# A change to a kernel

A Trainium2 kernel in raw Bass. Each change is traced through the code before it is run; then its result is given, and at the end why.

## The inputs

From the reference program:

~~~python
D_MODEL = 2048
BATCH = 1
SEQ = 256
DEPTH = 1
DEC_BATCH = 8
DEC_SEQ = 8
PAST_LEN = 2048
PAGE_SIZE = 128
MIX_WIDTH = D_MODEL // 2
RWKV_HEAD_DIM = 64
RWKV_HEADS = MIX_WIDTH // RWKV_HEAD_DIM
DECAY_RANK = 64
AAA_RANK = 64
GATE_RANK = 128
SGU_CHUNK = 128
SGU_GROUPS = 8
SGU_GROUP_DIM = MIX_WIDTH // SGU_GROUPS
XATTN_HEADS = 4
XATTN_HEAD_DIM = MIX_WIDTH // XATTN_HEADS
MEM_LEN = 256
N_BRANCH = 3
D_FF = 11 * D_MODEL // 4
CONV_WIDTH = 3
RMS_EPS = 1e-6
LN_EPS = 1e-5
GN_EPS = 64e-5
N_SHIFT = 3 * MIX_WIDTH + DECAY_RANK + AAA_RANK + GATE_RANK
N_IN = N_SHIFT + 2 * MIX_WIDTH + MIX_WIDTH + N_BRANCH * D_MODEL
kernel_name = 'rwkv7_sgu_memxattn_gated_hybrid_step'
_drawn_inputs = setup_inputs
def setup_inputs(seed: int = 0) -> dict:
    key = jax.random.key(seed)
    ks = iter(jax.random.split(key, 48))
    f32 = jnp.float32
    L, D, W, F2 = DEPTH, D_MODEL, MIX_WIDTH, 2 * D_FF
    nrm = lambda shape, s: jax.random.normal(next(ks), shape, f32) * s
    gain = lambda shape: 1.0 + nrm(shape, 0.05)
    return {
        'x_prompt': nrm((BATCH, SEQ, D), 1.0),
        'x_sample': nrm((DEC_BATCH, DEC_SEQ, D), 1.0),
        'mem_prompt': nrm((BATCH, MEM_LEN, D), 1.0),
        'state_wkv': nrm((L, DEC_BATCH, RWKV_HEADS, RWKV_HEAD_DIM, RWKV_HEAD_DIM), 0.3),
        'state_shift': nrm((L, DEC_BATCH, N_SHIFT), 1.0),
        'cache_mem_k': nrm((L, DEC_BATCH, MEM_LEN, XATTN_HEADS, XATTN_HEAD_DIM), 1.0),
        'cache_mem_v': nrm((L, DEC_BATCH, MEM_LEN, XATTN_HEADS, XATTN_HEAD_DIM), 1.0),
        'state_ffn_conv': nrm((L, DEC_BATCH, CONV_WIDTH - 1, F2), 1.0),
        'g_pre_mix': gain((L, D)),
        'w_in': nrm((L, D, N_IN), D ** -0.5),
        'mu_shift': jax.random.uniform(next(ks), (L, N_SHIFT), f32),
        'w0': jax.random.uniform(next(ks), (L, W), f32, -5.0, -0.5),
        'w_decay': nrm((L, DECAY_RANK, W), DECAY_RANK ** -0.5),
        'a0': nrm((L, W), 0.5),
        'w_aaa': nrm((L, AAA_RANK, W), AAA_RANK ** -0.5),
        'w_gate': nrm((L, GATE_RANK, W), GATE_RANK ** -0.5),
        'k_k': 0.85 + nrm((L, W), 0.05),
        'k_a': gain((L, W)),
        'r_k': nrm((L, RWKV_HEADS, RWKV_HEAD_DIM), 0.1),
        'lnx_w': gain((L, W)),
        'lnx_b': nrm((L, W), 0.02),
        'sgu_g': gain((L, W)),
        'sgu_b': nrm((L, W), 0.02),
        'w_s': nrm((L, SGU_GROUPS, SGU_CHUNK, SGU_CHUNK), SGU_CHUNK ** -0.5),
        'b_s': 1.0 + nrm((L, SGU_GROUPS, SGU_CHUNK), 0.1),
        'g_mem': gain((L, D)),
        'w_mem_k': nrm((L, D, W), D ** -0.5),
        'w_mem_v': nrm((L, D, W), D ** -0.5),
        'w_branch': nrm((L, N_BRANCH, W, D), W ** -0.5),
        'w_out': nrm((L, D, D), D ** -0.5),
        'g_post_mix': gain((L, D)),
        'g_pre_ffn': gain((L, D)),
        'w_up': nrm((L, D, F2), D ** -0.5),
        'conv_w': nrm((L, CONV_WIDTH, F2), CONV_WIDTH ** -0.5),
        'conv_b': nrm((L, F2), 0.02),
        'w_down': nrm((L, D_FF, D), D_FF ** -0.5),
        'g_post_ffn': gain((L, D)),
    }
def setup_inputs(seed=0):
    import zlib
    import numpy as np
    out = dict(_drawn_inputs(seed))
    spreads = {}
    factors = {'lnx_b': 6.371, 'sgu_b': 2.835, 'conv_b': 3.433}
    for name, (base, spread) in spreads.items():
        noise = np.random.default_rng([zlib.crc32(name.encode()), seed]).standard_normal(out[name].shape)
        drawn = base * np.exp(spread * noise) if base else spread * noise
        out[name] = __import__('jax').numpy.asarray(drawn.astype(out[name].dtype))
    for name, factor in factors.items():
        out[name] = (out[name] * factor).astype(out[name].dtype)
    return out
~~~

## The kernel

This version passes the check below. Parts that the changes do not touch are left out, as marked.

~~~python
from contextlib import ExitStack, contextmanager
import concourse.bass as bass
from concourse import mybir
F32 = mybir.dt.float32
F32R = mybir.dt.float32r
ALU = mybir.AluOpType
ACT = mybir.ActivationFunctionType
AX_X = mybir.AxisListType.X
ds = bass.ds
P = 128
D = 2048
KD = D // P
TP, NB, TB = 256, 8, 8
TS = NB * TB
T = TP + TS
W = D // 2
KW = W // P
# ... lines 18 to 20 left out
KSH = NSH // P
# ... lines 22 to 27 left out
DFF = 11 * D // 4
# ... lines 29 to 33 left out
RMS_EPS, LN_EPS, GN_EPS = 1e-6, 1e-5, 64e-5
# ... lines 35 to 41 left out
T_OUT, T_FFN = 154, 170
PARTS_FFN = 2 * U_FFN
PARAMS = [("g_pre_mix", D), ("mu_shift", NSH), ("w0", W), ("a0", W), ("k_k", W), ("k_a", W), ("r_k", W),
          ("lnx_w", W), ("lnx_b", W), ("sgu_g", W), ("sgu_b", W), ("g_mem", D), ("g_post_mix", D),
          ("g_pre_ffn", D), ("g_post_ffn", D), ("conv_w", 3 * F2), ("conv_b", F2)]
COL = {}
_at = 0
for _name, _n in PARAMS:
    COL[_name] = _at
    _at += _n // P
NPRM = _at
class Prog:
# ... lines 54 to 59 left out
    def do(self, ins, name=None):
        name = name or self.own
        ins.then_inc(self.sem(name), 1)
        self.n[name] = self.n.get(name, 0) + 1
        self.eng.wait_ge(self.sem(name), self.value(name))
    @contextmanager
    def loop(self, start, end, per):
        with self.eng.Fori(start, end) as i:
            first = {m: self.n.get(m, 0) for m in per}
            self.k, self.i = dict(per), i
            for m in per:
                self.n[m] = first[m] - per[m] * start
# ... lines 72 to 76 left out
        for m in per:
            self.n[m] = first[m] + per[m] * (end - start)
def hybrid_step(nc, A, O):
    ctx = ExitStack()
    with ctx:
        sems = {}
        def S(name):
            if name not in sems:
                sems[name] = ctx.enter_context(nc.semaphore(name))
            return sems[name]
# ... lines 87 to 91 left out
        ah = sb("ah", [P, KD, T], F32R)
        al_ = sb("al", [P, KD, T], F32R)
        bh = sb("bh", [P, KW, T], F32R)
        bl = sb("bl", [P, KW, T], F32R)
        mix = sb("mix", [P, KD, T])
        rwr = sb("rw", [P, KSH * T + 256])
        rw = rwr[:, 0:KSH * T].rearrange("p (k t) -> p k t", k=KSH)
        qr = sb("q", [P, KW * XT_])
        q = qr[:, :].rearrange("p (k t) -> p k t", k=KW)
        wk = sb("work", [P, 5120])
        zz = sb("small", [P, 1664])
        prm = sb("prm", [P, NPRM])
        ident = sb("ident", [P, P])
        ones = sb("ones", [P, P])
# ... lines 106 to 113 left out
        bank = [ctx.enter_context(nc.psum_tensor(f"bank{i}", [P, 512], F32)) for i in range(8)]
        mixf = mix[:, :, :].rearrange("p k t -> p (k t)")
        rep8 = zz[0:NB, 1300:1364]
        gs = zz[:, 0:2 * T].rearrange("p (c t) -> p c t", c=2)
        def mslot(n):
            return mixf[:, T * n:T * (n + 1)]
        def wslot(n):
            return wk[:, T * n:T * (n + 1)]
        def c5(ap):
            return ap.rearrange("p (c t) -> p c t", c=NC)
        def pcol(name, j, n=1):
            c = COL[name] + j
            return prm[:, c:c + n] if isinstance(c, int) else prm[:, ds(c, n)]
# ... lines 127 to 140 left out
        def load_unit(sp, src, c, k=0, i=0):
# ... lines 142 to 148 left out
            sp.dma_start(raw[c % 2][:, :].rearrange("p (k n) -> p k n", n=src.shape[2]), src)\
# ... lines 150 to 153 left out
        def hi_unit(act, c, k=0, i=0, pk=None):
# ... lines 155 to 157 left out
            pe_left(act, c, k, i, 2 * k if pk is None else pk)
            act.activation(hi[c % NS][:, :], raw[c % 2][:, :], ACT.Copy).then_inc(S("hi_done"), 1)
        def lo_unit(dve, c, k=0, i=0, pk=None):
            if c >= U_END:
                return
            dve.wait_ge(S("hi_done"), lin(c + 1, k, i))
            pe_left(dve, c, k, i, 2 * k if pk is None else pk)
            dve.tensor_tensor(lo[c % NS][:, :], raw[c % 2][:, :], hi[c % NS][:, :], ALU.subtract)\
               .then_inc(S("lo_done"), 1)
        def bank_free(pe, t, k=0, i=0):
            if t >= 4:
                pe.wait_ge(S(f"tile_out{t % 4}"), lin(t // 4, k // 4, i))
        def three(pe, out, a_hi, a_lo, b_hi, b_lo, first, last):
            pe.matmul(out, a_hi, b_hi, start=first, stop=False)
            pe.matmul(out, a_hi, b_lo, start=False, stop=False)
            return pe.matmul(out, a_lo, b_hi, start=False, stop=last)
        def pe_group_steps(pe, u, t, xh, xl, units, uk=0, tk=0, i=0, chunks=None):
            for h in range(units):
                pe.wait_ge(S("lo_done"), lin(u + h + 1, uk, i))
                s = (u + h) % NS
                for c in range(2):
# ... lines 179 to 185 stand in the diff
                                     xh[:, 8 * h + k, :], xl[:, 8 * h + k, :], h + k == 0, h == units - 1 and k == 7)
                        if k == 7:
                            last.then_inc(S("parts"), 1)
                        if k % 2:
                            yield
        def pe_group(*args):
            for _ in pe_group_steps(*args):
                pass
        def tile_ready(eng, u, pk=0, i=0, part=2):
            eng.wait_ge(S("parts"), lin(parts_of(u) if part == 2 else parts_of(u) - 2 + part, pk, i))
        def kv(w, k0, n0, nk=8, nn=256):
            return w.rearrange("(kt p) n -> p kt n", p=P)[:, k0:k0 + nk, ds(n0, nn) if not isinstance(n0, int) else slice(n0, n0 + nn)]
        x_tok = [wk[:, 896:896 + D], wk[:, 896 + D:896 + 2 * D], qr[0:TS, 0:D]]
        mem_tok = [rwr[:, 0:D], rwr[:, D:2 * D]]
        mkv_stage = [rwr[:, 2 * D + 512 * j:2 * D + 512 * j + 512] for j in range(4)]
        shift_t = zz[:, 1400:1608].rearrange("p (b k) -> p b k", b=NB)
        last_t = rwr[:, KSH * T:KSH * T + 234]
        sh_stage = rwr[:, KSH * T:KSH * T + 256]
        keep_mu = sb("keep_mu", [P, KSH])
        ss, rs = zz[:, 220:225], zz[:, 225:230]
# ... lines 206 to 208 left out
        def pool_constants(pool, pp):
            def full(ap, v):
                pp.do(pool.memset(ap, v))
            def keep(ap, op, base, pattern, cm, fill=0.0, name=None):
                pp.do(pool.affine_select(out=ap, in_=ap, compare_op=op, fill=fill, base=base, pattern=pattern,
                                         channel_multiplier=cm), name)
            full(ident[:, :], 0.0)
            keep(ident[:, :], ALU.not_equal, 0, [[-1, P]], 1, 1.0)
            full(ones[:, :], 1.0)
# ... lines 218 to 228 left out
            for h in range(2):
                r = slice(64 * h, 64 * h + 64)
# ... lines 231 to 254 left out
        def sp_parameters_and_x(sp):
            row = 0
            for name, n in PARAMS:
                src = A[name].rearrange("(r p) -> r p", p=P)
                k, at = n // P, 0
                while at < k:
                    m = min(k - at, P - row % P)
                    c = 128 * (row // P)
                    sp.dma_start(wk[row % P:row % P + m, c:c + 128], src[at:at + m, :]).then_inc(S("par_in"), 16)
# ... lines 264 to 266 left out
            sp.dma_start(wk[:, 640:768], shift[0:P, :]).then_inc(S("par_in"), 16)
            sp.dma_start(wk[0:80, 768:896], shift[P:208, :]).then_inc(S("par_in"), 16)
# ... lines 269 to 277 left out
        def entry_act(act, aa):
            for k in range(2):
# ... lines 280 to 282 left out
                aa.do(act.activation(mixf[:, 0:D], mem_tok[k], ACT.Square, accum_out=ss[:, k:k + 1]), "sum_mem" if k else None)
            act.wait_ge(S("ms_ready"), 1)
            aa.do(act.activation(rs[:, 0:2], ss[:, 0:2], ACT.Sqrt), "rms_ready")
            act.wait_ge(S("entry_ps"), 2)
            aa.do(act.activation(prm[:, 0:512], bank[4][:, :], ACT.Copy))
            aa.do(act.activation(prm[:, 512:NPRM], bank[5][:, 0:NPRM - 512], ACT.Copy))
            aa.do(act.activation(zz[:, 1400:1608], bank[5][:, 128:336], ACT.Copy), "prm_ready")
            for k in range(8):
                act.wait_ge(S("mem_g"), k + 1)
                aa.do(act.activation(ah[:, 2 * k:2 * k + 2, 0:MEM], memg(k), ACT.Copy), "mem_hi")
        def memg(k):
            return mixf[:, 512 * (k % 2):512 * (k % 2) + 512].rearrange("p (a t) -> p a t", a=2)
        def entry_dve(dve, vv):
            vv.do(dve.memset(ss, 1.0), "rs_zero")
            dve.wait_ge(S("sum_mem"), 1)
            vv.do(dve.tensor_scalar(ss[:, 0:2], ss[:, 0:2], 1.0 / D, RMS_EPS, ALU.mult, ALU.add), "ms_ready")
            dve.wait_ge(S("rms_ready"), 1)
            vv.do(dve.reciprocal(rs[:, 0:2], rs[:, 0:2]))
# ... lines 301 to 303 left out
            vv.do(dve.tensor_scalar(keep_mu[:, :], prm[:, COL["mu_shift"]:COL["mu_shift"] + KSH], -1.0, 1.0, ALU.mult, ALU.add))
            vv.do(dve.tensor_scalar(half_b[:, :], prm[:, COL["w0"]:COL["w0"] + 2 * KW + 1], 0.5, None, ALU.mult))
            dve.wait_ge(S("consts"), 1)
            vv.do(dve.tensor_tensor(m_id[:, :], ident[:, 0:64], ident[:, 64:128], ALU.add))
            for k in range(9):
                if k < 8:
                    dve.wait_ge(S("entry_ps"), 3 + k)
                    g = bc(pcol("g_mem", 2 * k, 2), MEM)
                    vv.do(dve.tensor_tensor(memg(k), bank[4 + k % 4][:, :].rearrange("p (a t) -> p a t", a=2), g, ALU.mult), "mem_g")
                if k:
                    n = k - 1
                    dve.wait_ge(S("mem_hi"), n + 1)
                    vv.do(dve.tensor_tensor(al_[:, 2 * n:2 * n + 2, 0:MEM], memg(n), ah[:, 2 * n:2 * n + 2, 0:MEM], ALU.subtract),
# ... lines 317 to 319 left out
        def entry_pe(pe):
            pe.wait_ge(S("consts"), 1)
            pe.wait_ge(S("par_in"), 16 * n_par)
            for j in range(4):
                last = pe.transpose(bank[4][:, 128 * j:128 * j + 128], wk[:, 128 * j:128 * j + 128], ident[:, :])
            last.then_inc(S("entry_ps"), 1)
            m = NPRM - 512
            pe.transpose(bank[5][:, 0:m], wk[0:m, 512:640], ident[0:m, 0:m])
            pe.transpose(bank[5][:, 128:256], wk[:, 640:768], ident[:, :])
            pe.transpose(bank[5][:, 256:336], wk[0:80, 768:896], ident[0:80, 0:80]).then_inc(S("entry_ps"), 1)
            pe.wait_ge(S("tok_normed"), 2)
            for k in range(8):
# ... lines 332 to 335 left out
                for a in range(2):
                    for t in range(2):
                        last = pe.transpose(bank[4 + k % 4][:, 256 * a + 128 * t:256 * a + 128 * t + 128],
                                            mem_tok[t][:, 128 * (2 * k + a):128 * (2 * k + a) + 128], ident[:, :])
                last.then_inc(S("entry_ps"), 1)
        def x_transposes(pe, toks, k, out):
            for t in range(3):
                m = TS if t == 2 else P
                last = pe.transpose(out[:, 128 * t:128 * t + m], toks[t][:, 128 * k:128 * k + 128], ident[0:m, 0:m])
            return last
        def mem_pe(pe):
            pe.wait_ge(S("mem_lo"), 8)
            for u in range(16):
                g, s = u // 4, u % NS
                if 7 <= u < 15:
                    for k in (2 * (u - 7), 2 * (u - 7) + 1):
# ... lines 352 to 355 left out
                        x_transposes(pe, x_tok, k, bank[4 + k % 4]).then_inc(S("entry_ps"), 1)
# ... lines 357 to 367 left out
        def mem_act(act, aa):
            for u in range(16):
# ... lines 370 to 376 left out
                if u % 4 == 3:
                    for t in range(2 * (u // 4), 2 * (u // 4) + 2):
# ... lines 379 to 383 left out
                        act.activation(mkv_stage[t % 4], bank[t % 4][:, :], ACT.Copy).then_inc(S(f"tile_out{t % 4}"), 1)
# ... lines 385 to 407 left out
        def mem_pool(pool):
            for t in range(8):
                pool.wait_ge(S(f"tile_out{t % 4}"), t // 4 + 1)
# ... lines 411 to 414 left out
        def split_x_act(act, aa):
            act.wait_ge(S("x_g"), KD)
# ... lines 417 to 463 left out
        def beside_act(act):
            def unit(n):
                hi_unit(act, U_W + n + 2)
            def group(g):
                for c in range(2):
                    b = (T_W + 2 * g + c) % 4
                    tile_ready(act, U_W + 2 * g + 1, part=c + 1)
                    if g < 4:
                        act.activation(q[:, 2 * g + c, 0:T], bank[b][:, 0:T], ACT.Copy).then_inc(S(f"tile_out{b}"), 1)
# ... lines 473 to 482 left out
        def beside_dve(dve):
            def unit(n):
                lo_unit(dve, U_W + n + 2)
            def group(g):
                for c in range(2) if g >= 4 else ():
# ... lines 488 to 496 left out
                    dve.scalar_tensor_tensor(out=s8[:, :, 0], in0=p8[:, :, 0], scalar=keep_mu[:, k:k + 1], in1=s8[:, :, 0],
                                             op0=ALU.mult, op1=ALU.add).then_inc(S(f"tile_out{b}"), 1)
# ... lines 499 to 514 left out
        sq = qr[:, 2316:2636]
# ... lines 516 to 542 left out
        def wkv_pool(pool, pp):
# ... lines 544 to 560 left out
            for j in range(KW):
# ... lines 562 to 570 left out
                for h in range(2):
                    src = s_out.rearrange("v (b h k) -> v b h k", b=NB, h=2)[:, :, h, :]
                    pool.dma_start(O["wkv_s"][:, 2 * j + h].rearrange("b v k -> v b k"), src).then_inc(S("state_stored"), 16)
# ... lines 574 to 593 left out
        def prepare_k(dve, vv, j, first=False):
# ... lines 595 to 616 left out
        def wkv_start_dve(dve, vv, beside):
            for t in range(4):
                dve.wait_ge(S(f"tile_out{t}"), (T_RW + 8) // 4)
# ... lines 620 to 639 left out
            for t in range(4):
                dve.wait_ge(S(f"tile_out{t}"), 14 if t >= 2 else 15)
# ... lines 642 to 766 left out
        def prepare_act(act, aa, j, ps=None, beside=None):
# ... lines 768 to 820 left out
        def shift_pe(pe):
            pe.wait_ge(S("rw_part"), KSH)
            pe.transpose(bank[4][:, 0:128], last_t[:, 0:128], ident[:, :])
            pe.transpose(bank[4][0:106, 128:256], last_t[:, 128:234], ident[:, :]).then_inc(S("last_ps"), 1)
        def wkv_start_pe(pe, steps):
# ... lines 826 to 836 left out
            pe.matmul(pbank("ssq")[:, 0:T], blk[:, :], sq, start=True, stop=True).then_inc(S("wkv_ps"), 1)
            products(ALL_W)
            pe.wait_ge(S("low_out"), 2)
        def wkv_pe(pe, n):
            u, t = U_BR[n], T_BR[n]
            for i in range(4 * n, 4 * n + 4):
# ... lines 843 to 878 left out
                def end(ins):
                    ins.then_inc(S("wkv_ps"), 1)
# ... lines 881 to 1012 left out
        def guv_pe(pe):
# ... lines 1014 to 1019 left out
            pe.matmul(bank[4][:, 0:T], ones[:, :], v_mu, start=True, stop=True).then_inc(S("sgu_ps"), 1)
            loop(3, 4)
        def guv_act(act, aa):
            def group(k, g, dst, at, i):
                for h in range(2):
                    hi_unit(act, U_GUQ + 2 * g + 2 + h, k, i)
                for c in range(2):
# ... lines 1027 to 1029 left out
                    act.activation(o, bank[t % 4][:, 0:T], ACT.Gelu_apprx_tanh).then_inc(S(f"tile_out{t % 4}"), 1)
# ... lines 1031 to 1041 left out
        def guv_dve(dve, vv):
# ... lines 1043 to 1046 left out
            for t in range(4):
                dve.wait_ge(S(f"tile_out{t}"), (T_GUQ + 8) // 4)
# ... lines 1049 to 1064 left out
        v_mu, v_rs = zz[:, 640:960], zz[:, 960:1280]
        bs_row = rw[0:1, 16:24, :]
        def sgu_pool(pool):
# ... lines 1068 to 1070 left out
            pool.dma_start(O["sgu_v"], vtok[0:TS, 2, :]).then_inc(S("sguv_stored"), 16)
        def sgu_dve(dve, vv, beside):
            for t in range(4):
                dve.wait_ge(S(f"tile_out{t}"), T_W // 4)
# ... lines 1075 to 1122 left out
        def sgu_pe(pe, steps):
            def end(ins):
                ins.then_inc(S("sgu_ps"), 1)
# ... lines 1126 to 1176 left out
        def attn_pool(pool):
            def load(b, dst, cache, mem, sem):
                src = A[cache][b].rearrange("(m p) h d -> p m (h d)", p=P) if b < NB else O[mem].rearrange("(m p) c -> p m c", p=P)
                pool.dma_start(dst, src).then_inc(S(sem), 16)
# ... lines 1181 to 1193 left out
            for n, src in enumerate((bh, bl)):
                pool.dma_start(A["sgu_parts"][n], src[:, :, :].rearrange("p k t -> p (k t)")).then_inc(S("sgu_away"), 16)
# ... lines 1196 to 1211 left out
        def attn_dve(dve, vv, beside):
# ... lines 1213 to 1215 left out
            for t in range(4):
                dve.wait_ge(S(f"tile_out{t}"), T_RW // 4)
# ... lines 1218 to 1287 left out
        def attn_pe(pe, steps):
            def end(ins):
                ins.then_inc(S("at_ps"), 1)
# ... lines 1291 to 1293 left out
            def keys(b, f):
# ... lines 1295 to 1301 left out
                for a in range(2):
                    for m in range(2):
                        c = 128 * (2 * f + a)
                        last = pe.transpose(bank[KT_BANK[f]][:, 256 * a + 128 * m:256 * a + 128 * m + 128], (kb if b else vb)[:, m, c:c + 128], ident[:, :])
                end(last)
            def turn_p(n, nv):
                pe.wait_ge(S("p_ready"), n + 1)
                pe.wait_ge(S("at_v"), nv)
                for m in range(2):
                    last = pe.transpose(bank[5][:, 128 * m:128 * m + 128], pr_[:, 128 * m:128 * m + 128], ident[:, :])
# ... lines 1312 to 1318 left out
            for b in range(NB):
# ... lines 1320 to 1350 left out
                for d in range(2):
                    last = pe.transpose(bank[5][:, 128 * d:128 * d + 128], o_tok[:, 128 * d:128 * d + 128], ident[:, :])
# ... lines 1353 to 1367 left out
            for n in range(8):
# ... lines 1369 to 1371 left out
                products(f"pp{n}")
# ... lines 1373 to 1381 left out
        def split_heads_act(act, aa, h):
            act.wait_ge(S("at_v"), 3 * NB + 4 * h + 4)
            act.wait_ge(S("sgu_away"), 32)
            aa.do(act.activation(bh[:, 2 * h:2 * h + 2, :], q[:, 2 * h:2 * h + 2, 0:T], ACT.Copy), "heads_hi")
# ... lines 1386 to 1389 left out
        def low_act(act, aa):
            act.wait_ge(S("heads_lo"), 1)
            for c in range(2):
                act.wait_ge(S(f"tile_out{(T_RW + c) % 4}"), (T_RW + c) // 4 + 1)
            aa.do(act.activation(wa_in[0:64, :], rw[0:64, 24, 0:T], ACT.Tanh), "sig_g")
            aa.do(act.activation(wa_in[64:128, :], rw[64:128, 24, 0:T], ACT.Copy), "sig_g")
            aa.do(act.activation(sg, rw[:, 25, 0:T], ACT.Tanh, scale=0.5), "sig_g")
        def branch_act_unit(act, j, i):
            hi_unit(act, U_BR[0] + j + 2, 6, i)
            if j % 3 == 1:
                for c in range(2):
# ... lines 1401 to 1403 left out
                    act.activation(gs[:, c, :], bank[t % 4][:, 0:T], ACT.Tanh, scale=0.5).then_inc(S(f"tile_out{t % 4}"), 1)
        def add_branch(dve, vv, n, g, c, i):
            tg = T_BR[0] + 4 * g + c
            tb = tg + 2
            dve.wait_ge(S(f"tile_out{tg % 4}"), 2 * i + tg // 4 + 1)
            tile_ready(dve, U_BR[0] + 3 * g + 2, 12, i, c + 1)
            gate = gs[:, c, :]
            dve.scalar_tensor_tensor(out=gate, in0=gate, scalar=1.0, in1=bank[tb % 4][:, 0:T],
                                     op0=ALU.add, op1=ALU.mult).then_inc(S(f"tile_out{tb % 4}"), 1)
            dve.wait_ge(S(f"tile_out{tb % 4}"), 2 * i + tb // 4 + 1)
            m = mix[:, ds(4 * i - 16 * n + 2 * g + c, 1), :].rearrange("p k t -> p (k t)")
            vv.do(dve.tensor_tensor(m, m, gate, ALU.add), "gate_free")
        def branch_pe(pe):
            with pe.Fori(8, 12) as i:
                for g in range(2):
                    pe_group(pe, U_BR[0] + 3 * g, T_BR[0] + 4 * g, ah, al_, 2, 6, 8, i)
                    pe.wait_ge(S("bl_ready"), 2)
                    pe_group(pe, U_BR[0] + 3 * g + 2, T_BR[0] + 4 * g + 2, bh, bl, 1, 6, 8, i)
        def branch_act(act, aa):
            tile_ready(act, U_BR[2] - 1)
            act.wait_ge(S("gated_out"), KW + 1)
            aa.do(act.activation(bh[:, :, :], rw[:, 0:KW, 0:T], ACT.Copy), "bh_ready")
# ... lines 1426 to 1436 left out
                        add_branch(dve, vv, 2, g, c, i)
        mo = wk[:, 0:5120].rearrange("p (k t) -> p k t", k=KD)
        red, rstd = zz[:, 640:960], zz[:, 960:1280]
        def square_act(act, n, src, k=0, i=0):
            act.wait_ge(S("squares_added"), lin(n + (3 if n >= KD else 1), k, i))
            act.activation(gs[:, n % 2, :], src, ACT.Square).then_inc(S("tile_squares"), 1)
        def add_squares_dve(dve, n, k=0, i=0):
            dve.wait_ge(S("tile_squares"), lin(n + 1, k, i))
            dve.wait_ge(S("squares_added"), lin(n + (4 if n >= KD else 2), k, i))
            dve.tensor_tensor(red, red, gs[:, n % 2, :], ALU.add).then_inc(S("squares_added"), 1)
        def start_squares_dve(dve, before):
            for n in range(2):
                dve.memset(red, 0.0).then_inc(S("squares_added"), 1)
                dve.wait_ge(S("squares_added"), before + n + 1)
        def out_pe(pe):
            with pe.Fori(0, 4) as i:
                for g in range(2):
                    pe_group(pe, U_OUT + 2 * g, T_OUT + 2 * g, ah, al_, 2, 4, 4, i, None if g else "mx_lo")
        def out_act(act, aa):
            tile_ready(act, U_OUT - 2)
# ... lines 1457 to 1462 stand in the diff
                        hi_unit(act, U_OUT + 2 * g + 2 + h, 4, i)
                    for c in range(2):
                        t = T_OUT + 2 * g + c
# ... lines 1466 to 1472 stand in the diff
                vv.do(dve.scalar_tensor_tensor(out=al_[:, 4 * c:4 * c + 4, :], in0=mix[:, 4 * c:4 * c + 4, :], scalar=0.5,
                                               in1=ah[:, 4 * c:4 * c + 4, :], op0=ALU.mult, op1=ALU.subtract), "mx_lo")
            dve.wait_ge(S("state_stored"), 48 * KW)
            dve.wait_ge(S("shift_stored"), 48)
            start_squares_dve(dve, 0)
            with dve.Fori(0, 4) as i:
                for g in range(2):
                    for h in range(2):
# ... lines 1481 to 1514 stand in the diff
        tail = rwr[:, 6960:6960 + 18 * 88].rearrange("p (r k) -> p r k", r=18)
        def res_pool(pool, pp):
            pool.wait_ge(S("bl_ready"), 2)
            for k in range(2):
                pool.dma_start(x2_tok[k], A["x_prompt"][128 * k:128 * k + 128, :]).then_inc(S("x2_in"), 16)
            pool.dma_start(x2_tok[2], A["x_sample"]).then_inc(S("x2_in"), 16)
# ... lines 1521 to 1581 stand in the diff
        facc = mo
        UF, TF = U_FFN, T_FFN
        def smp_c(t):
            return t[:, :, TP + 2:CEXT].rearrange("p k (b t) -> p k b t", b=NB)
        def up_pe(pe, u, t, k=0, i=0, chunks=None):
            for g in range(2):
                pe_group(pe, u + 2 * g, t + 2 * g, ah, al_, 2, 12 if k else 0, 24 if k else 0, i, None if g else chunks)
        def down_pe(pe, u, t, k=0, i=0, c=0):
            pe.wait_ge(S("ff_lo"), lin(c, 2 if k else 0, i))
            for g in range(4):
                pe.wait_ge(S("lo_done"), lin(u + g + 1, 12 if k else 0, i))
                s = (u + g) % NS
                for c4 in range(4):
                    tt = t + 4 * g + c4
                    bank_free(pe, tt, 24 if k else 0, i)
                    for kk in range(4):
                        o = 512 * kk + 128 * c4
                        last = three(pe, bank[tt % 4][:, 0:T], hi[s][:, o:o + P], lo[s][:, o:o + P],
                                     bh[:, kk, :], bl[:, kk, :], kk == 0, kk == 3)
                    last.then_inc(S("parts"), 1)
        def ffn_pe(pe):
            up_pe(pe, UF, TF, 0, 0, "hn_lo")
# ... lines 1604 to 1608 left out
            down_pe(pe, U_END - 4, T_FFN + 8 + 24 * (NCH - 1), 0, 0, 2 * NCH)
        def ffn_act(act, aa):
            def rows(u, t, q, g, k=0, i=0):
                tk, pk = (24, 32) if k else (0, 0)
                for c in range(2):
# ... lines 1614 to 1617 left out
                    act.activation(ext[:, l, 2:2 + TP], bank[b][:, 0:TP], ACT.Copy)
                    act.activation(smp_c(ext)[:, l, :, 2:2 + TB], bank[b][:, TP:T].rearrange("p (b t) -> p b t", b=NB),
                                   ACT.Copy).then_inc(S(f"tile_out{b}"), 1)
# ... lines 1621 to 1623 left out
            def gate():
                act.wait_ge(S("gate_conv"), aa.value("gate_act") + 1)
                aa.do(act.activation(rwr[:, 1352:2704], rwr[:, 1352:2704], ACT.Gelu_apprx_tanh), "gate_act")
            def split(turn):
                act.wait_ge(S("ff"), turn + 1)
                aa.do(act.activation(bh[:, 0:4, 0:TP], cval[:, :, 0:TP], ACT.Copy), "ff_hi")
                aa.do(act.activation(bh[:, 0:4, TP:T].rearrange("p k (b t) -> p k b t", b=NB), smp_c(cval)[:, :, :, 0:TB], ACT.Copy),
# ... lines 1631 to 1653 left out
            for g in range(5):
                hi_unit(act, U_END - 2 + g)
                for n in range(4 * g - 4, 4 * g) if g else ():
                    t = T_FFN + 8 + 24 * (NCH - 1) + n
                    act.wait_ge(S(f"tile_out{t % 4}"), t // 4 + 1)
                    square_act(act, KD + n, facc[:, n, :])
        def ffn_dve(dve, vv):
            def conv(t, q, k=0, i=0):
                l, half = q % 4, q // 4 % 2
                dst = cval if half else cgate
                dve.wait_ge(S(f"tile_out{t % 4}"), lin(t // 4 + 1, 6 if k else 0, i))
                tile = KF * half + 4 * (q // 8) + l
                def col(c):
                    return ds(4 * i + c, 1) if k else slice(c, c + 1)
                vv.do(dve.tensor_copy(smp_c(ext)[:, l, :, 0:2],
                                      cst.rearrange("p (b r) k -> p b r k", r=2)[:, :, :, col(tile)].rearrange("p b r k -> p b (r k)")))
                for j in range(3):
                    w = prm[:, col(COL["conv_w"] + 88 * j + tile)]
                    o, x = dst[:, l, 0:336], ext[:, l, j:j + 336]
                    if j == 0:
                        vv.do(dve.tensor_scalar(o, x, w, prm[:, col(COL["conv_b"] + tile)], ALU.mult, ALU.add))
                    else:
                        vv.do(dve.scalar_tensor_tensor(out=o, in0=x, scalar=w, in1=o, op0=ALU.mult, op1=ALU.add),
# ... lines 1677 to 1680 left out
            def value(turn):
                dve.wait_ge(S("gate_act"), turn + 1)
                vv.do(dve.tensor_tensor(rwr[:, 2704:4056], rwr[:, 2704:4056], rwr[:, 1352:2704], ALU.mult), "ff")
# ... lines 1684 to 1690 left out
            def down(u, t, g, k=0, i=0):
                for c in range(4):
# ... lines 1693 to 1696 left out
                    dve.tensor_tensor(f, f, bank[b][:, 0:T], ALU.add).then_inc(S(f"tile_out{b}"), 1)
                    dve.wait_ge(S(f"tile_out{b}"), lin(tt // 4 + 1, 6 if k else 0, i))
            for u in range(8):
                lo(UF + u)
                if u == 1:
                    dve.wait_ge(S("cst_out"), 3)
# ... lines 1703 to 1732 left out
            start_squares_dve(dve, KD + 2)
            for g in range(4):
                down(U_END - 4, T_FFN + 8 + 24 * (NCH - 1), g)
                lo(U_END - 4 + g)
                if g:
                    for n in range(4 * g - 4, 4 * g):
                        add_squares_dve(dve, KD + n)
            for n in range(12, 16):
                add_squares_dve(dve, KD + n)
        PER_F = {"dve": 39, "gate_conv": 1, "ext_free": 8, "ff": 1, "ff_lo": 2}
        y_stage = [rwr[:, 0:D], rwr[:, D:2 * D], rwr[0:TS, 2 * D:3 * D]]
        tail_stage = raw[0]
        def end_act(act, aa):
            for t in range(4):
                act.wait_ge(S(f"tile_out{t}"), 434 // 4 + (1 if t < 434 % 4 else 0))
            rms_root_act(act, aa, 2)
            for f in range(4):
                act.wait_ge(S("tail_ps"), f + 1)
                w = 512 if f < 3 else 128
                aa.do(act.activation(tail_stage[:, 512 * f:512 * f + w], bank[4 + f][:, 0:w], ACT.Copy), "tail_out")
# ... lines 1753 to 1757 left out
        def end_dve(dve, vv):
            dve.wait_ge(S("squares_added"), 2 * KD + 4)
# ... lines 1760 to 1765 left out
        def end_pe(pe):
            rms_pe(pe, 2)
            pe.wait_ge(S("rms_ready_t"), 3)
# ... lines 1769 to 1807 left out
        def _(pool):
            pp = Prog(pool, S, "pool")
# ... lines 1810 to 1818 left out
        def _(sp):
# ... lines 1820 to 1849 left out
            def down(rows, c, k, i):
                src = A["w_down"].rearrange("(c kt p) n -> p c kt n", kt=4, p=P)
# ... lines 1852 to 1933 left out
def kernel(**inputs):
# ... lines 1935 to 1939 left out
    arrays, ins, outs = {}, {}, {}
    for name, shape in _INS.items():
        a = _np.ascontiguousarray(_np.asarray(inputs[name])).reshape(shape)
        arrays[f"in_{name}"] = a
        ins[name] = nc.dram_tensor(f"in_{name}", a.shape, _mybir.dt.from_np(a.dtype), kind="ExternalInput").ap()
    for name, shape, _ in _OUTS:
        outs[name] = nc.dram_tensor(f"out_{name}", shape, _mybir.dt.float32, kind="ExternalOutput").ap()
    ins["sgu_parts"] = nc.dram_tensor("sgu_parts", (2, P, KW * T), F32R, kind="Internal").ap()
# ... lines 1948 to 1950 left out
~~~

## The check

Each version is built for the chip and then run in the instruction-level simulator with its race detector on. The run must end, and the outputs must be finite and agree with the reference within bounds. A version can fail by a data race, a semaphore race, a deadlock, NaN or inf, wrong values, a read of memory that it has not written, or a refusal by the build. The simulator fills memory that was never written with NaN and refuses most reads of bytes that still belong to an earlier tile. The race detector takes semaphore waits and drains, with what follows from them, as order. Queue order serves between TensorE's matmuls and transposes, except in the row-tile case below; on another engine it does not order a compute instruction's write after an earlier compute instruction's read, whatever the distance. It also counts as data races, when nothing orders them, two engines on one PSUM bank and 32-partition quadrant, reads included; two matmuls from different row tiles of one tiling mode into one bank and quadrant; and two Pool instructions in which different Q7 cores both read or both write the same 16 partitions, the cores being counted from each operand's start partition. A wait on an engine's compute instruction covers its earlier compute instructions. Most reads of SBUF or PSUM bytes last written under another tensor's name are refused, padding included.

## Change 1, to the kernel above

~~~diff
--- before.py
+++ after.py
@@ -179,7 +179,9 @@
                     if h == 0:
                         bank_free(pe, t + c, tk, i)
                     for k in range(8):
-                        if chunks and c == 0 and k % 4 == 0:
+                        if chunks == "hn_lo" and c == 0 and k % 2 == 0:
+                            pe.wait_ge(S(chunks), 4 * h + k // 2 + 1)
+                        elif chunks and c == 0 and k % 4 == 0:
                             pe.wait_ge(S(chunks), 2 * h + k // 4 + 1)
                         o = 256 * k + 128 * c
                         last = three(pe, bank[(t + c) % 4][:, 0:T], hi[s][:, o:o + P], lo[s][:, o:o + P],
@@ -1457,6 +1459,7 @@
             for c in range(4):
                 act.wait_ge(S("gate_free"), 38 + 4 * c)
                 aa.do(act.activation(ah[:, 4 * c:4 * c + 4, :], mix[:, 4 * c:4 * c + 4, :], ACT.Copy, scale=0.5), "mx_hi")
+            aa.do(act.activation(v_rs[:, 0:1], v_rs[:, 0:1], ACT.Sqrt)) if False else None
             with act.Fori(0, 4) as i:
                 for g in range(2):
                     for h in range(2):
@@ -1466,7 +1469,8 @@
                         tile_ready(act, U_OUT + 2 * g + 1, 8, i, c + 1)
                         square_act(act, 2 * g + c, bank[t % 4][:, 0:T], 4, i)
                         act.activation(mo[:, ds(4 * i + 2 * g + c, 1), :].rearrange("p k t -> p (k t)"),
-                                       bank[t % 4][:, 0:T], ACT.Copy).then_inc(S(f"tile_out{t % 4}"), 1)
+                                       bank[t % 4][:, 0:T], ACT.Copy, scale=prm[:, ds(4 * i + COL["g_post_mix"] + 2 * g + c, 1)])\
+                           .then_inc(S(f"tile_out{t % 4}"), 1)
         def out_dve(dve, vv):
             for c in range(4):
                 dve.wait_ge(S("mx_hi"), c + 1)
@@ -1481,34 +1485,53 @@
                         lo_unit(dve, U_OUT + 2 + 2 * g + h, 4, i)
                     for c in range(2):
                         add_squares_dve(dve, 2 * g + c, 4, i)
-        red_more = gs[:, 0, :]
-        def rms_squares_act(act, aa, src, sq, ready=None):
-            for c in range(4):
-                if ready:
-                    act.wait_ge(S(ready), 4 * (c + 1))
-                aa.do(act.activation(sq[:, 1280 * c:1280 * c + 1280], src[:, 1280 * c:1280 * c + 1280], ACT.Square), "rms_squares")
         def rms_root_act(act, aa, n):
             act.wait_ge(S("rms_mean"), n + 1)
             aa.do(act.activation(rstd, rstd, ACT.Sqrt), "rms_root")
-        def rms_dve(dve, vv, n, sq):
-            for c in range(4):
-                dve.wait_ge(S("rms_squares"), c + 1)
-                vv.do(dve.tensor_reduce(red_more if c else red, sq[:, 1280 * c:1280 * c + 1280].rearrange("p (k t) -> p t k", k=4),
-                                        AX_X, ALU.add), None)
-                if c:
-                    vv.do(dve.tensor_tensor(red, red, red_more, ALU.add), "rms_sum" if c == 3 else None)
-            rms_root_dve(dve, vv, n)
         def rms_root_dve(dve, vv, n):
             dve.wait_ge(S("rms_ps"), n + 1)
             vv.do(dve.tensor_scalar(rstd, bank[4][:, 0:T], 1.0 / D, RMS_EPS, ALU.mult, ALU.add), "rms_mean")
             dve.wait_ge(S("rms_root"), n + 1)
             vv.do(dve.reciprocal(rstd, rstd), "rms_ready_t")
         def rms_pe(pe, n):
-            if n == 1:
-                pe.wait_ge(S("rms_sum"), 1)
-            else:
-                pe.wait_ge(S("squares_added"), KD + 2 if n == 0 else 2 * KD + 4)
+            pe.wait_ge(S("squares_added"), 2 * KD + 4)
             pe.matmul(bank[4][:, 0:T], ones[:, :], red, start=True, stop=True).then_inc(S("rms_ps"), 1)
+        def token_rows(k):
+            return TS if k == 2 else P
+        tok_rms = zz[:, 1280:1283]
+        r_copy = zz[:, 1296:1616]
+        diag = [zz[0:token_rows(k), 960 + 128 * k:960 + 128 * k + token_rows(k)] for k in range(3)]
+        def token_sums_pe(pe, n, sq, first=True, last=True):
+            for k in range(3):
+                r = token_rows(k)
+                ins = pe.matmul(bank[0][0:r, 4 * n + k:4 * n + k + 1], sq[:, 128 * k:128 * k + r], ones[:, 0:1],
+                                start=first, stop=last, skip_group_check=True)
+            return ins
+        def token_root_dve(dve, vv, n):
+            dve.wait_ge(S("rms_ps"), n + 1)
+            for r, cols in ((P, slice(0, 2)), (TS, slice(2, 3))):
+                src = bank[0][0:r, 4 * n + cols.start:4 * n + cols.stop]
+                vv.do(dve.tensor_scalar(tok_rms[0:r, cols], src, 1.0 / D, RMS_EPS, ALU.mult, ALU.add),
+                      "rms_mean" if r == TS else None)
+            dve.wait_ge(S("rms_root"), n + 1)
+            for r, cols in ((P, slice(0, 2)), (TS, slice(2, 3))):
+                vv.do(dve.reciprocal(tok_rms[0:r, cols], tok_rms[0:r, cols]))
+            for k in range(3):
+                r = token_rows(k)
+                vv.do(dve.tensor_scalar(diag[k], ident[0:r, 0:r], tok_rms[0:r, k:k + 1], None, ALU.mult),
+                      "rms_ready_t" if k == 2 else None)
+        def token_root_act(act, aa, n):
+            act.wait_ge(S("rms_mean"), n + 1)
+            aa.do(act.activation(tok_rms[:, 0:2], tok_rms[:, 0:2], ACT.Sqrt))
+            aa.do(act.activation(tok_rms[0:TS, 2:3], tok_rms[0:TS, 2:3], ACT.Sqrt), "rms_root")
+        def spread_pe(pe, n, out):
+            pe.wait_ge(S("rms_ready_t"), n + 1)
+            for o in out:
+                for k in range(3):
+                    r = token_rows(k)
+                    last = pe.matmul(o[:, 128 * k:128 * k + r], ones[0:r, :], diag[k], start=True, stop=True)
+            last.then_inc(S("rms_spread"), 1)
+        BY_POOL = (3, 5, 7, 9, 11, 13, 15)
         x2_tok = [rwr[:, 0:D], rwr[:, D:2 * D], rwr[0:TS, 2 * D:3 * D]]
         cst_raw = qr[:, 0:11 * P]
         cst = rwr[:, 5552:5552 + 16 * 88].rearrange("p (r k) -> p r k", r=16)
@@ -1521,61 +1544,77 @@
             pool.dma_start(cst_raw.rearrange("p (j n) -> p j n", n=P),
                            A["state_ffn_conv"].rearrange("b r (k c) -> (b r k) c", c=P).rearrange("(j p) c -> p j c", p=P))\
                 .then_inc(S("x2_in"), 16)
+            pool.wait_ge(S("r_copied"), 1)
+            for k in BY_POOL:
+                pp.do(pool.tensor_tensor(mo[:, k, :], mo[:, k, :], r_copy, ALU.mult), "out_scaled")
             pool.wait_ge(S("res_ps"), KD)
             pp.do(pool.memset(ext[:, :, 0:2], 0.0))
             pp.do(pool.memset(rwr[:, 1352:4056], 0.0), "ext_set")
-            pool.wait_ge(S("hn_lo"), 4)
+            pool.wait_ge(S("hn_lo"), 8)
             pp.do(pool.memset(wk[:, 0:5120], 0.0), "sum_zero")
         def res_act(act, aa):
             for t in range(4):
                 act.wait_ge(S(f"tile_out{t}"), T_FFN // 4 + (1 if t < T_FFN % 4 else 0))
             act.wait_ge(S("mx_lo"), 4)
-            rms_root_act(act, aa, 0)
-            rms_squares_act(act, aa, mixf, wk[:, 0:5120], "h_ready")
-            rms_root_act(act, aa, 1)
-            for c in range(4):
-                act.wait_ge(S("hn"), 4 * (c + 1))
-                aa.do(act.activation(ah[:, 4 * c:4 * c + 4, :], mo[:, 4 * c:4 * c + 4, :], ACT.Copy), "hn_hi")
+            token_root_act(act, aa, 0)
+            act.wait_ge(S("rms_spread"), 1)
+            aa.do(act.activation(r_copy, bank[2][:, 0:T], ACT.Copy), "r_copied")
+            for k in range(KD):
+                act.wait_ge(S("h_ready"), k + 1)
+                aa.do(act.activation(mo[:, k, :], mix[:, k, :], ACT.Square), "h_squared")
+            token_root_act(act, aa, 1)
+            for c in range(8):
+                act.wait_ge(S("hn"), 2 * (c + 1))
+                aa.do(act.activation(ah[:, 2 * c:2 * c + 2, :], mo[:, 2 * c:2 * c + 2, :], ACT.Copy), "hn_hi")
             for f in range(3):
                 act.wait_ge(S("cst_ps"), f + 1)
                 w = 512 if f < 2 else 384
-                aa.do(act.activation(rwr[:, 5552 + 512 * f:5552 + 512 * f + w], bank[4 + f][:, 0:w], ACT.Copy), "cst_out")
+                aa.do(act.activation(rwr[:, 5552 + 512 * f:5552 + 512 * f + w], bank[5 + f][:, 0:w], ACT.Copy), "cst_out")
         def res_dve(dve, vv):
             dve.wait_ge(S("squares_added"), KD + 2)
-            rms_root_dve(dve, vv, 0)
+            token_root_dve(dve, vv, 0)
+            dve.wait_ge(S("rms_spread"), 1)
             for k in range(KD):
-                vv.do(dve.scalar_tensor_tensor(out=mo[:, k, :], in0=mo[:, k, :], scalar=pcol("g_post_mix", k), in1=rstd,
-                                               op0=ALU.mult, op1=ALU.mult))
+                if k in BY_POOL:
+                    dve.wait_ge(S("out_scaled"), BY_POOL.index(k) + 1)
+                else:
+                    vv.do(dve.tensor_tensor(mo[:, k, :], mo[:, k, :], bank[1][:, 0:T], ALU.mult))
                 dve.wait_ge(S("res_ps"), k + 1)
                 vv.do(dve.tensor_tensor(mix[:, k, :], mo[:, k, :], bank[4 + k % 4][:, 0:T], ALU.add), "h_ready")
-            rms_dve(dve, vv, 1, wk[:, 0:5120])
+            token_root_dve(dve, vv, 1)
+            dve.wait_ge(S("rms_spread"), 2)
             def lo_parts(c):
                 dve.wait_ge(S("hn_hi"), c + 1)
-                vv.do(dve.tensor_tensor(al_[:, 4 * c:4 * c + 4, :], mo[:, 4 * c:4 * c + 4, :], ah[:, 4 * c:4 * c + 4, :],
+                vv.do(dve.tensor_tensor(al_[:, 2 * c:2 * c + 2, :], mo[:, 2 * c:2 * c + 2, :], ah[:, 2 * c:2 * c + 2, :],
                                         ALU.subtract), "hn_lo")
-            for c in range(4):
-                for k in range(4 * c, 4 * c + 4):
-                    vv.do(dve.scalar_tensor_tensor(out=mo[:, k, :], in0=mix[:, k, :], scalar=pcol("g_pre_ffn", k), in1=rstd,
+            for c in range(8):
+                for k in range(2 * c, 2 * c + 2):
+                    vv.do(dve.scalar_tensor_tensor(out=mo[:, k, :], in0=mix[:, k, :], scalar=pcol("g_pre_ffn", k), in1=bank[4][:, 0:T],
                                                    op0=ALU.mult, op1=ALU.mult), "hn")
                 if c:
                     lo_parts(c - 1)
-            lo_parts(3)
+            lo_parts(7)
         def res_pe(pe):
-            rms_pe(pe, 0)
+            pe.wait_ge(S("squares_added"), KD + 2)
+            for t in range(4):
+                pe.wait_ge(S(f"tile_out{t}"), T_FFN // 4 + (1 if t < T_FFN % 4 else 0))
+            token_sums_pe(pe, 0, red).then_inc(S("rms_ps"), 1)
             pe.wait_ge(S("x2_in"), 64)
+            for k in range(4):
+                x_transposes(pe, x2_tok, k, bank[4 + k]).then_inc(S("res_ps"), 1)
+            spread_pe(pe, 0, (bank[1], bank[2]))
             for k in range(KD):
-                if k >= 4:
-                    pe.wait_ge(S("h_ready"), k - 3)
-                else:
-                    pe.wait_ge(S("rms_ready_t"), 1)
-                x_transposes(pe, x2_tok, k, bank[4 + k % 4]).then_inc(S("res_ps"), 1)
-            pe.wait_ge(S("h_ready"), KD)
-            rms_pe(pe, 1)
-            pe.wait_ge(S("rms_ready_t"), 2)
+                if k + 4 < KD:
+                    pe.wait_ge(S("h_ready"), k + 1)
+                    x_transposes(pe, x2_tok, k + 4, bank[4 + k % 4]).then_inc(S("res_ps"), 1)
+                pe.wait_ge(S("h_squared"), k + 1)
+                last = token_sums_pe(pe, 1, mo[:, k, :], k == 0, k == KD - 1)
+            last.then_inc(S("rms_ps"), 1)
             for f in range(3):
                 for j in range(4 * f, min(4 * f + 4, 11)):
-                    last = pe.transpose(bank[4 + f][:, 128 * (j % 4):128 * (j % 4) + 128], cst_raw[:, 128 * j:128 * j + 128], ident[:, :])
+                    last = pe.transpose(bank[5 + f][:, 128 * (j % 4):128 * (j % 4) + 128], cst_raw[:, 128 * j:128 * j + 128], ident[:, :])
                 last.then_inc(S("cst_ps"), 1)
+            spread_pe(pe, 1, (bank[4],))
         ext = rwr[:, 0:1352].rearrange("p (k t) -> p k t", k=4)
         cgate = rwr[:, 1352:2704].rearrange("p (k t) -> p k t", k=4)
         cval = rwr[:, 2704:4056].rearrange("p (k t) -> p k t", k=4)
~~~

### Trace

1. Hunks in order.
 - `pe_group_steps`: chunk waits for `hn_lo` become `4 * h + k // 2 + 1`.
 - `out_act`: a statement under `if False`; the copy into `mo` gains a per-partition `scale` from `prm`.
 - Helpers: `rms_squares_act`, `rms_dve` and `red_more` go. `token_sums_pe` (bank 0), `token_root_*`, `spread_pe`, `tok_rms`, `r_copy`, `diag` and `BY_POOL` come.
 - `res_pool`: seven multiplies on `mo`, with `r_copied` and `out_scaled`; the `hn_lo` wait becomes 8.
 - `res_act`, `res_dve`, `res_pe`: new chain over banks 0, 1, 2 and 4, with `rms_spread` and `h_squared`; cst goes to banks 5..7.

2. `hn_lo` counts. `lo_parts` runs for c = 0..7, giving 8 increments of two k-tiles each. PE waits 1, 2, 3, 4 at h=0 (k=0,2,4,6) and 5..8 at h=1, reading `xh[:, 8*h+k]`. At h=1, k=6 it needs tiles 14 and 15, which is part 8. The pool's wait for 8 matches the last part. The `mx_lo` caller takes the `elif`, as before.

3. Scaled copy. `square_act` reads the bank unscaled, so the mean square excludes g; the gain then enters `mo` once, and `res_dve` no longer multiplies by `g_post_mix`. The index is `4*i + COL + 2*g + c`, tiles 0..15. The Trainium skill's ScalarE page allows a scale as a [128,1] pointer operand. The `if False` expression issues nothing.

4. `small` layout, 1664 columns. `red` is 640:960, and `diag` is 960:1088, 1088:1216 and 1216:1280 (64 rows). `tok_rms` is 1280:1283 and `r_copy` 1296:1616. These are disjoint. DVE writes `tok_rms[0:128,0:2]` and `[0:64,2]` before ACT's roots read exactly those parts. The uses of `rep8` and `shift_t` by name lie in left-out code.

5. First norm. PE waits `squares_added` 18 and all `tile_out`: with T_FFN=170, 43, 43, 42, 42. Banks 0..3 are therefore drained. `token_sums_pe(pe, 0, red)` writes columns 0, 1, 2 of bank 0, each one `start=True, stop=True` matmul. Stationary [128,r] and moving [128,1] give [r,1]. Each matmul is complete in itself, so a later clear of bits does no harm, as data stays. DVE reads after `rms_ps` 1, ACT roots after `rms_mean` 1, DVE makes `diag`, and PE spreads after `rms_ready_t` 1 into banks 1 and 2. `ones.T @ diag` broadcasts the reciprocal over partitions. Shapes agree: 128+128+64 = 320.

6. Could PSUM engines collide in the residual loop? DVE reads bank 1 and banks 4..7; PE writes bank 0 and, for tile k+4, bank 4+k%4 only after `h_ready` k+1. ACT reads bank 2 once. DVE's bank 0 read for n=0 precedes `rms_ready_t` 1, on which PE waits before later bank 0 writes. No overlap exists.

7. Pool share of `mo`. Pool waits `r_copied`, which ACT raises after its own `mo` copies, so those have landed. DVE skips tiles 3, 5, ..., 15 and waits `out_scaled` 1..7 by index. ACT then squares into `mo[:, k, :]` after `h_ready` k+1, behind DVE's read. PE reads after `h_squared` k+1. DVE overwrites `mo` with hn after `rms_spread` 2, raised behind the PE sums. Each reuse is covered.

8. Is there a cycle? PE does four transposes, the spread, then at trip k waits `h_ready` k+1 and `h_squared` k+1. DVE at tile k needs `res_ps` k+1: 4 are given up front, and trip k gives k+5. ACT needs only `h_ready`. Pool's `memset` follows its multiplies and `res_ps` 16. At k=15 no transpose is issued, and total `res_ps` is 16. Every wait can be met.

9. Second sums. Trip k calls `token_sums_pe(pe, 1, mo[:, k, :], k == 0, k == KD - 1)`, writing columns 4, 5, 6 of bank 0 with `start=first`. Do three open groups in one bank survive? The order at k=0 is:
 - column 4, partitions 0..127, `start=True`;
 - column 5, partitions 0..127, `start=True`;
 - column 6, partitions 0..63, `start=True`.
 The Trainium skill's PSUM page says a `first_mm` matmul clears the bits of the whole 2 KiB bank on each quadrant written, not only of its columns. The column 5 matmul therefore clears column 4's bits in all four quadrants. The column 6 matmul clears column 5's bits in quadrants 0 and 1.

10. At k=1, all three have `start=False`. Column 4's bits are clear, so it overwrites: the k=0 squares of tokens 0..127 are lost. Column 5 overwrites on partitions 0..63, tokens 128..191, and adds on 64..127. Column 6 adds correctly. From k=2 to k=15 everything adds. `skip_group_check=True` changes no bit. No zeroing of these columns with start left off is present, and the columns being disjoint does not help when each carries `start=True`.

11. Size of the fault. For tokens 0..191 the sum covers 15 of 16 tiles, 1920 of 2048 features. The mean square comes out about 6% low and the reciprocal root about 3% high. That factor goes through `bank[4]` into `hn` for those tokens. The later norm removes a common scale in part, but the gelu, the biased convolution and mixing with unaffected tokens 192 and on do not scale alike. About a percent of the ffn term should remain, while the kernel keeps hi/lo splits for near-float32 products. The bound itself is not printed. Everything is finite.

12. Remaining places. cst transposes into banks 5..7 follow `h_squared` 16, so DVE has read them. `spread_pe(pe, 1, (bank[4],))` has the same cover, and FFN matmuls use banks 0..3 while DVE still reads bank 4. The end phase counts `rms_ps`, `rms_mean`, `rms_root` and `rms_ready_t` to 3; residual code gives 2 of each. FFN's first write to banks 0..2 waits `hn_lo` 1, behind all their readers.

13. Weighing. Ordering and space close on the printed lines. The one fault is the interleaved `start=True` groups in bank 0, certain on every schedule because PE issues them in fixed order. The forecast is finite but wrong outputs; the doubt is whether the bound catches the residue.

Verdict before the run: it gives wrong values (chance of passing: 14 in 100).

### Result

The version passed the check.

## Why change 1 passed

A near version failed with a data race:

~~~text
PsumBankConflict: PSUM bank conflict (core 0): Activation READ(bank1) and the earlier DVE READ(bank1) both use PSUM bank 1, partitions 0-31, and nothing orders them: the earlier instruction is DVE instruction #1116 and engine Activation is only synchronized with DVE instructions through #1115.
Prior Instruction I-5204 : DVE TensorTensor wait:S[rms_spread]>=1 out=[dt.float32@work_set:[[5120, 128], [1, 320]]] in=[dt.float32@work_set:[[5120, 128], [1, 320]], dt.float32@bank1_set:[[512, 128], [1, 320]]] op=AluOpType.mult  update:S[dve]++1
[cut]
~~~

From that version to this one:

~~~diff
--- before.py
+++ after.py
@@ -1527,7 +1527,8 @@
         def spread_pe(pe, n, out):
             pe.wait_ge(S("rms_ready_t"), n + 1)
-            for k in range(3):
-                r = token_rows(k)
-                last = pe.matmul(out[:, 128 * k:128 * k + r], ones[0:r, :], diag[k], start=True, stop=True)
+            for o in out:
+                for k in range(3):
+                    r = token_rows(k)
+                    last = pe.matmul(o[:, 128 * k:128 * k + r], ones[0:r, :], diag[k], start=True, stop=True)
             last.then_inc(S("rms_spread"), 1)
         BY_POOL = (3, 5, 7, 9, 11, 13, 15)
@@ -1558,5 +1559,5 @@
             token_root_act(act, aa, 0)
             act.wait_ge(S("rms_spread"), 1)
-            aa.do(act.activation(r_copy, bank[1][:, 0:T], ACT.Copy), "r_copied")
+            aa.do(act.activation(r_copy, bank[2][:, 0:T], ACT.Copy), "r_copied")
             for k in range(KD):
                 act.wait_ge(S("h_ready"), k + 1)
@@ -1602,5 +1603,5 @@
             for k in range(4):
                 x_transposes(pe, x2_tok, k, bank[4 + k]).then_inc(S("res_ps"), 1)
-            spread_pe(pe, 0, bank[1])
+            spread_pe(pe, 0, (bank[1], bank[2]))
             for k in range(KD):
                 if k + 4 < KD:
@@ -1614,5 +1615,5 @@
                     last = pe.transpose(bank[5 + f][:, 128 * (j % 4):128 * (j % 4) + 128], cst_raw[:, 128 * j:128 * j + 128], ident[:, :])
                 last.then_inc(S("cst_ps"), 1)
-            spread_pe(pe, 1, bank[4])
+            spread_pe(pe, 1, (bank[4],))
         ext = rwr[:, 0:1352].rearrange("p (k t) -> p k t", k=4)
         cgate = rwr[:, 1352:2704].rearrange("p (k t) -> p k t", k=4)
~~~

The place closest to breaking is the fan-out after `spread_pe(pe, 0, (bank[1], bank[2]))`. Its `rms_spread` increment releases two engines at once. ACT runs `aa.do(act.activation(r_copy, bank[2][:, 0:T], ACT.Copy), "r_copied")`, and DVE begins multiplying by `bank[1][:, 0:T]`. Neither waits for the other.

In the near version ACT copied from `bank[1]`. The message reports an Activation READ and DVE I-5204, a TensorTensor waiting on `rms_spread` >= 1, both in bank 1, partitions 0-31. Synchronization reached only DVE #1115, one before #1116. The ACT instruction is not printed by id. In `res_act` the differing copy line is the only read of bank 1, and every later ACT read there waits for `h_ready`, which covers that DVE multiply.

The deciding rule is that two engines may not be unordered in one bank and quadrant, reads included. The message and the Trainium skill's PSUM page agree on it. The loop `for o in out` writes the spread twice, so each reader has its own bank. Pool takes the spread only from the SBUF `r_copy`, after `r_copied`.

The pass does not settle the interleaved `start=first` sums in bank 0. By the skill page each `start=True` clears the bits across the bank, in the quadrants it writes. Whether the simulator clears less, or the bounds absorb the loss, is not shown; chip behaviour was not run.

The trace in hindsight. The verdict was wrong, and steps 11 and 13 led to it. Step 11 says "About a percent of the ffn term should remain" without a calculation, and step 13 treats that as a likely failure although the bound is not printed. The trace also assumed that the simulator loses the k=0 squares exactly as the skill page says of the chip.

Steps 9 and 10 recount correctly under that page: columns 4, 5 and 6, tokens 0..191, 15 of 16 tiles. This remains a possible chip fault in the passing version, not run.

The printed code gave reason for lower confidence. The sums only scale `hn`, and `rms_pe(pe, 2)` normalizes again later, removing a common factor, as step 11 noted in part. Tokens 192 and on keep full sums, including the last prompt tokens and every sample token. What survives is the residue of the gelu, of the biases and of the convolution's mixing of tokens with different factors, which the trace named but never calculated.

Step 6 did visit the near version's fault, with "ACT reads bank 2 once", and closed it correctly, though briefly: it did not mention that ACT and DVE are released by the same `rms_spread` value.

To carry over. When one semaphore value releases two engines onto a PSUM result, check that they read different banks or quadrants, or are ordered. When a PSUM accumulation loss looks certain by the chip's rules, carry its size through later normalizations before forecasting wrong values.
